# A change to a kernel

A Trainium2 kernel in raw Bass. Each change is traced through the code before it is run; then its result is given, and at the end why.

## The inputs

From the reference program:

~~~python
D_MODEL = 1024
BATCH = 1
SEQ = 256
DEPTH = 2
CHUNK = 64
EPS = 1e-6
HEAD_DIM = 64
ATTN_WIDTH = D_MODEL // 2
ATTN_HEADS = ATTN_WIDTH // HEAD_DIM
ROPE_DIM = HEAD_DIM // 4
ROPE_THETA = 500000.0
IDX_HEADS = 4
IDX_DIM = 64
IDX_SCALE = (IDX_DIM ** -0.5) * (IDX_HEADS ** -0.5)
TOPK_MAX = 256
QBLOCK = 64
CONV_WIDTH = D_MODEL // 2
CONV_GROUPS = 8
CONV_K = 3
N_BRANCH = 2
MLP_HIDDEN = 4 * D_MODEL
PROJ_SIZES = (ATTN_WIDTH, ATTN_WIDTH, ATTN_WIDTH, IDX_HEADS * IDX_DIM, IDX_DIM, IDX_HEADS,
              CONV_WIDTH, CONV_WIDTH, CONV_WIDTH, N_BRANCH * D_MODEL)
IN_COLS = sum(PROJ_SIZES)
DEPTH_2 = 1
N_HEADS_A = 8
N_KV_A = 2
GROUP_A = N_HEADS_A // N_KV_A
N_HEADS_B = 8
WINDOW = 128
WIN_BLOCK = 128
T5_BUCKETS = 32
T5_MAX_DIST = 128
GRID_W = 64
NA_ROWS = 8
NA_COLS = 16
PEER_HEADS = 8
PEER_KEYS = 128
N_EXPERTS = PEER_KEYS * PEER_KEYS
PEER_QDIM = 256
PEER_HALF = PEER_QDIM // 2
PEER_TOPK = 16
PEER_CHUNK = 128
NEG = -1e30
W_QA = N_HEADS_A * HEAD_DIM
def setup_inputs(seed=0):
    out = dict(first_inputs(seed))
    for name, value in second_inputs(seed + 1).items():
        if name != "x":
            out[name + "_2"] = value
    return out
def setup_inputs(seed=0):
    import zlib
    import numpy as np
    out = dict(_drawn_inputs(seed))
    spreads = {}
    factors = {'norm1_g_2': 4.387,
     'sink_a_2': 64.0,
     'out_norm_a_2': 58.667,
     'out_norm_b_2': 51.328,
     'final_g_2': 23.235,
     'norm2_g_2': 13.419}
    for name, (base, spread) in spreads.items():
        noise = np.random.default_rng([zlib.crc32(name.encode()), seed]).standard_normal(out[name].shape)
        drawn = base * np.exp(spread * noise) if base else spread * noise
        out[name] = __import__('jax').numpy.asarray(drawn.astype(out[name].dtype))
    for name, factor in factors.items():
        out[name] = (out[name] * factor).astype(out[name].dtype)
    return out
~~~

## The kernel

This version passes the check below. Parts that the changes do not touch are left out, as marked.

~~~python
import numpy as np
from contextlib import ExitStack
import concourse.bass as bass
from concourse import mybir
F32 = mybir.dt.float32
F32R = mybir.dt.float32r
U32 = mybir.dt.uint32
ALU = mybir.AluOpType
ACT = mybir.ActivationFunctionType
AX = mybir.AxisListType
ENG = mybir.EngineType
P = 128
T, D = 256, 1024
NT, KD = T // P, D // P
LAYERS = 2
H, DH = 8, 64
W = H * DH
KW = W // P
# ... lines 19 to 21 left out
TAPS = 3
HID = 4 * D
KH = HID // P
# ... lines 25 to 27 left out
GRID_W, NA_ROWS, NA_COLS = 64, 8, 16
ROWS = T // GRID_W
PH, PK, PT = 8, 128, 16
BIAS_W = T + P
T5_W = BIAS_W + P
NA_DR = 2 * ROWS - 1
# ... lines 34 to 37 left out
RING = 4
# ... lines 39 to 47 left out
class Line:
    def __init__(self, eng, sem):
        self.eng, self.sem, self.n, self.seen = eng, sem, 0, {}
    def wait(self, *marks):
        for mark in marks:
            if mark is None:
                continue
            sem, value = mark
            if isinstance(value, int):
                if self.seen.get(sem.name, 0) >= value:
                    continue
                self.seen[sem.name] = value
            self.eng.wait_ge(sem, value)
    def done(self, instruction):
        instruction.then_inc(self.sem, 1)
        self.n += 1
        return self.sem, self.n
    def go(self, marks, method, *args, **kw):
        self.wait(*marks)
        return self.done(method(*args, **kw))
    def restart(self):
        self.n, self.seen = 0, {}
def build(nc, stream, x_in, gains1, gains2, conv_w, b_ada, c_cols, kept_in, rope_in, na_mask_in,
          t5_in, t5_hot, rpb_pad, sinks, sub_keys, gain_out, out):
    ctx = ExitStack()
    with ctx:
        def sb(c, name, shape, dt=F32):
            return c.enter_context(nc.sbuf_tensor(name, shape, dt))
        def sem(name):
            return ctx.enter_context(nc.semaphore(name))
        t5_dram = nc.dram_tensor("t5_by_distance", [1, H * T5_W], F32, kind="Internal").ap()
        t5_rows = nc.dram_tensor("t5_rows", [P, H * T5_W], F32, kind="Internal").ap()
        rpb_rows = nc.dram_tensor("rpb_rows", [GRID_W, H * NA_DR * P], F32, kind="Internal").ap()
        x_dram = nc.dram_tensor("x_parked", [NT, P, D], F32, kind="Internal").ap()
        gate_dram = nc.dram_tensor("gate2_parked", [1, D], F32, kind="Internal").ap()
# ... lines 83 to 85 left out
        u_hi = sb(ctx, "u_hi", [P, KD, T], F32R)
        u_lo = sb(ctx, "u_lo", [P, KD, T], F32R)
        a_hi = sb(ctx, "a_hi", [P, 2, T], F32R)
        a_lo = sb(ctx, "a_lo", [P, 2, T], F32R)
# ... lines 90 to 95 stand in the diff
        s_split = sem("s_split")
# ... lines 97 to 106 stand in the diff
            "s_z", "s_chain", "s_ha", "s_hb", "s_g", "s_m", "s_ah", "s_al"))
# ... lines 108 to 116 stand in the diff
            nc.sync.dma_start(raw[:, s, :], stream[s]).then_inc(landed[s], 16)
        def load_piece(i, s):
            nc.sync.wait_ge(s_split, i * RING + (s + 1 - RING))
            nc.sync.dma_start(raw[:, s, :], stream[bass.ds(i * RING + s, 1), :, :].rearrange(
# ... lines 121 to 138 left out
        def next_piece(last=False):
# ... lines 140 to 148 left out
        def mm3(o, lh, ll, rh, rl, start, stop):
            M.matmul(o, lh, rh, start=start, stop=False, skip_group_check=True)
            M.matmul(o, lh, rl, start=False, stop=False, skip_group_check=True)
            return M.matmul(o, ll, rh, start=False, stop=stop, skip_group_check=True)
        def piece_b(o, rhs_hi, rhs_lo, kt=KD, parts=1, last=False):
# ... lines 154 to 160 left out
        def piece_a(o, lhs, ks, width, first, final):
            s = next_piece()
            for j, k in enumerate(ks):
                for tt in range(NT):
                    lh, ll = (u[:, k, tt * P:(tt + 1) * P] for u in lhs)
                    for n in range(width // 512):
                        col = j * width + n * 512
                        i = mm3(o[tt][n], lh, ll, w_hi[:, s, col:col + 512],
# ... lines 169 to 175 stand in the diff
        def restart_lines():
            nc.multi_engine_barrier(compute)
            for line in lines:
                line.eng.sem_clear(line.sem)
                line.restart()
            nc.multi_engine_barrier(compute)
            free.clear()
        def transposes(b, sources, marks):
            take(b)
            PE.wait(*marks)
            for j, src in enumerate(sources):
                i = M.transpose(bank[b][:, j * P:(j + 1) * P], src, ident)
            return PE.done(i)
        def split_bank(src, hi, lo, mark, extra=()):
            m = AC.go((mark, *extra), S.activation, hi, src, ACT.Copy)
            return VE.go((m, mark), V.tensor_tensor, lo, src, hi.bitcast(F32), ALU.subtract), m
        def inverse_root(ss, width, n):
            c = [ss[:, j, 0:n] for j in range(5)]
            m = VE.go(ss_marks, V.tensor_scalar, c[1], c[0], 1.0 / width, EPS, ALU.mult, ALU.add)
            m = VE.go((m,), V.reciprocal, c[2], c[1])
            m = AC.go((m,), S.activation, c[3], c[2], ACT.Sqrt)
            m = VE.go((m,), V.tensor_tensor, c[4], c[3], c[3], ALU.mult)
            m = VE.go((m,), V.tensor_tensor, c[4], c[4], c[1], ALU.mult)
            m = VE.go((m,), V.tensor_scalar, c[4], c[4], -0.5, 1.5, ALU.mult, ALU.add)
            return VE.go((m,), V.tensor_tensor, c[3], c[4], c[3], ALU.mult)
        def load_roots():
            AC.go((), S.activation, st[:, 9, 0:1], kept[:, 0:1], ACT.Sqrt)
        def row_scales(x, junk, marks):
            for tt in range(NT):
                for n in range(2):
# ... lines 206 to 216 stand in the diff
                    m = VE.go((r,), V.scalar_tensor_tensor, xn[:, tt, cols], x[:, tt, cols],
                              st[:, 3, tt:tt + 1], gain[:, cols], ALU.mult, ALU.mult)
                    if shift is not None:
                        m = VE.go((m,), V.tensor_tensor, xn[:, tt, cols], xn[:, tt, cols],
                                  shift[:, cols], ALU.add)
                    b = 6 + g % 2
                    t = transposes(b, [xn[:, tt, k * P:(k + 1) * P] for k in range(4 * g, 4 * g + 4)],
                                   (m,))
                    rows = slice(tt * P, (tt + 1) * P)
                    m1 = AC.go((t,), S.activation, u_hi[:, 4 * g:4 * g + 4, rows],
                               bank[b][:, :].rearrange("p (k n) -> p k n", k=4), ACT.Copy)
                    pending = (b, g, rows, m1, t)
# ... lines 229 to 234 stand in the diff
            dst = u_lo[:, 4 * g:4 * g + 4, rows]
            m = VE.go((m1, t), V.tensor_tensor, dst, bank[b][:, :].rearrange("p (k n) -> p k n", k=4),
                      u_hi[:, 4 * g:4 * g + 4, rows].bitcast(F32), ALU.subtract)
            free[b] = (m1, m)
            return m
        def add_to_x(x, mark):
            out_marks = [[None, None], [None, None]]
            load_roots()
            for tt in range(NT):
                for n in range(2):
                    b = 2 * tt + n
                    cols = x[:, tt, n * 512:(n + 1) * 512]
# ... lines 247 to 254 left out
        SAME_GROUP = [slice(h, h + 2) for h in range(0, H, 2)]
        SAME_PARITY = [slice(h, h + 3, 2) for h in (0, 1, 4, 5)]
        def attention(tt, nk, q, k, v, bias, bias_mark, buf, o, marks, pairs, sink=None):
# ... lines 258 to 274 stand in the diff
                m = VE.go((m,), V.tensor_reduce, nm, p[:, :, 0:nk], AX.X, ALU.max, negate=True)
            else:
                m = VE.go((m,), V.tensor_reduce, mx, p[:, :, 0:nk], AX.X, ALU.max)
# ... lines 278 to 283 left out
            for h in range(H):
                m1 = AC.go((m,), S.activation, p[:, h, 0:nk], p[:, h, 0:nk], ACT.Exp,
# ... lines 286 to 291 left out
            else:
                m = VE.go((m1,), V.reciprocal, ri, sm)
            yield
# ... lines 295 to 301 stand in the diff
                    src = bank[b][:, :].rearrange("p (h n) -> p h n", h=4)
                    if n % 2:
                        e1 = VE.go((t, buf.get("pt_free")), V.tensor_copy, dst, src)
# ... lines 305 to 307 left out
                    PE_marks = buf.setdefault("pt_marks", {})
                    PE_marks[n] = e1
                    n += 1
# ... lines 311 to 328 stand in the diff
                for _ in range(every):
                    next(side, None)
            for _ in side:
                pass
        ph1 = ctx.enter_context(ExitStack())
# ... lines 334 to 340 stand in the diff
        ph1a = ph1.enter_context(ExitStack())
        gains = sb(ph1a, "gains", [P, 2 * LAYERS, D])
        rope = sb(ph1a, "rope", [P, 2, 2 * T])
        turn = sb(ph1a, "turn", [P, P])
        cw_all = sb(ph1a, "cw_all", [P, LAYERS, KW * TAPS])
        cw = sb(ph1a, "cw", [P, KW, TAPS])
# ... lines 347 to 352 left out
        rot = sb(ph1a, "rot", [P, 2, 2 * T])
        cc = sb(ph1a, "cc", [P, 2, 2 * T])
        prod = sb(ph1a, "prod", [P, KW, T + TAPS - 1])
# ... lines 356 to 383 stand in the diff
            def main_part():
                take(4)
                m = piece_b([bank[4][:, 0:T]], *U)
# ... lines 387 to 432 left out
                for f in (0, 2):
# ... lines 434 to 443 left out
                    m2 = piece_b([bank[b][:, T:2 * T]], *U)
# ... lines 445 to 450 left out
                for f in range(0, 2 * KD, 2):
# ... lines 452 to 458 left out
                    free[b] = (m,)
                    got["gate"] = m
                    yield
# ... lines 462 to 468 stand in the diff
                m = VE.go((t, got.get(("rot", b))), V.tensor_tensor, r, bank[b][:, 0:n],
                          rope[:, 1, 0:n], ALU.mult)
                free[b] = (m,)
                m1 = VE.go((t, got[name, f]), V.tensor_tensor, d, d, rope[:, 0, 0:n], ALU.mult)
# ... lines 473 to 475 left out
            def side_part():
# ... lines 477 to 479 left out
                PE.wait(got["iwT"])
# ... lines 481 to 492 left out
                for tt in range(NT):
                    nk = (tt + 1) * P
                    PE.wait(got["iq", 0, "r"], got["ik", 0, "r"])
# ... lines 496 to 508 left out
                    for h in range(IH):
                        src = bank[b[h % 2]][:, (h // 2) * nk:(h // 2 + 1) * nk]
# ... lines 511 to 518 left out
                    src = sc
                    for r in range(TOPK // 8):
# ... lines 521 to 523 left out
                        src = dst
# ... lines 525 to 533 left out
                rope_of("k", kT, 2, 2, 6)
                yield
                rope_of("q", qT, 0, 2, 7)
# ... lines 537 to 542 stand in the diff
                    def rows(tensor, h, cols):
                        return tensor[(h % 2) * DH:(h % 2 + 1) * DH, h // 2, cols]
                    yield from attention(
# ... lines 546 to 553 left out
                    cols = slice(tt * P, (tt + 1) * P)
                    m2, m1 = split_bank(bank[7][:, :].rearrange("p (k n) -> p k n", k=KW),
# ... lines 556 to 560 left out
            u_read = (s_used, dyn(RING) + at["piece"])
            PE.wait(*got["o"], *got["y"])
            for g in range(KD // 2):
# ... lines 564 to 575 left out
                m1 = VE.go((mc,), V.tensor_tensor, rot[:, e, :], bank[pc][:, :], g1, ALU.mult)
                free[pc] = (m1,)
                m = VE.go((m, m1), V.tensor_tensor, cc[:, e, :], cc[:, e, :], rot[:, e, :], ALU.add)
                m2, m1 = split_bank(cc[:, e, :].rearrange("p (a n) -> p a n", a=2),
# ... lines 580 to 582 left out
                if g % 2:
                    PE.wait(m1, m2) if g == KD // 2 - 1 else None
            acc = acc_banks()
# ... lines 586 to 593 stand in the diff
                if not first:
                    nc.tensor.wait_ge(s_act, (tile - 2) * 3 + 1)
                m = piece_b([bank[4 + q][:, 0:T]], *U)
# ... lines 597 to 599 left out
                nc.scalar.activation(relu[:, q, :], bank[4 + q][:, 0:T], ACT.Relu).then_inc(s_relu, 1)
                nc.vector.wait_ge(s_relu, tile + 1)
                nc.vector.tensor_tensor(relu[:, q, :], relu[:, q, :], bank[4 + q][:, 0:T],
                                        ALU.mult).then_inc(s_act, 1)
# ... lines 604 to 606 left out
                nc.vector.tensor_copy(a_hi[:, q, :], relu[:, q, :]).then_inc(s_act, 1)
# ... lines 608 to 637 left out
        at["quads"], at["piece"] = 0, LAYERS * N_LAYER
        restart_lines()
        ph1a.close()
# ... lines 641 to 652 stand in the diff
        kaT, vaT = sb(ph1b, "kaT", [P, T]), sb(ph1b, "vaT", [P, T])
# ... lines 654 to 703 stand in the diff
                if k < KD - 1:
                    yield
            for n in range(2):
                cols = ada[:, g, n * 512:(n + 1) * 512]
                mm = VE.go((m, (s_bada, 16)), V.tensor_tensor, cols, cols, bank[b[n]][:, :], ALU.add)
# ... lines 709 to 729 stand in the diff
            for n, (dst, f, parts, name) in enumerate(plan):
                b = 4 + n % 2
                take(b)
# ... lines 733 to 747 left out
            for tt in range(NT):
                mv = AC.go((m,), S.activation, v_sb[:, tt, :], bank[4 + tt][:, :], ACT.Copy)
                free[4 + tt] = (mv,)
# ... lines 751 to 778 stand in the diff
                i = M.transpose(bank[7][:, tt * P:(tt + 1) * P], vaT[:, tt * P:(tt + 1) * P], ident)
            t = PE.done(i)
# ... lines 781 to 813 stand in the diff
        last = m
        x_marks = [[None, None], [None, None]]
        load_roots()
        for tt in range(NT):
# ... lines 818 to 834 stand in the diff
        GROUP = 4
        rows_a = sb(ctx, "rows_a", [P, 2, GROUP, P])
        rows_b = sb(ctx, "rows_b", [P, 2, GROUP, FIRST])
# ... lines 838 to 854 left out
        AC.wait((s_park, 32))
        VE.wait((s_park, 32))
# ... lines 857 to 866 left out
        PE.wait(m, (s_sk, 16))
# ... lines 868 to 879 left out
        VE.wait(m)
        CH = Line(nc.vector, s_chain)
# ... lines 882 to 947 left out
        with nc.Fori(0, PH, engines=compute) as h:
# ... lines 949 to 959 left out
        def weigh():
# ... lines 961 to 970 left out
            PE.wait(m)
# ... lines 972 to 985 left out
        AC.wait(scores_read)
        weave(ups2(), weigh())
        AC.wait(got["sel"])
        VE.wait(got["sel"])
# ... lines 990 to 999 left out
        def maps(q, g, done, cols, ahead=True):
# ... lines 1001 to 1003 left out
            M.wait_ge(s_ha, g + (done + 1))
# ... lines 1005 to 1008 left out
        def apply(q, g, done, cols):
            n = cols.stop - cols.start
            V.wait_ge(s_g, g + (done + 1))
            zt = byt[:, bass.ds(g * GROUP, GROUP), cols]
            V.tensor_tensor(zt, zt, bank[6 + q][:, 0:GROUP * n].rearrange("p (t j) -> p t j", t=GROUP),
                            ALU.mult).then_inc(s_m, 1)
# ... lines 1015 to 1047 left out
        def expert_down(q, tile, first=False, last=False, more=True):
# ... lines 1049 to 1051 left out
            M.wait_ge(s_al, tile + 1)
# ... lines 1053 to 1088 left out
        xr = Z[:, 0:NT * D].rearrange("p (t n) -> p t n", t=NT)
        g2, gf = Z[:, NT * D:(NT + 1) * D], Z[:, (NT + 1) * D:(NT + 2) * D]
        yo = Z[:, (NT + 2) * D:(2 * NT + 2) * D].rearrange("p (t n) -> p t n", t=NT)
        S.dma_start(xr, x_dram.rearrange("t p d -> p t d")).then_inc(s_back, 16)
        S.dma_start(g2, gate_dram.partition_broadcast(P).rearrange("p a n -> p (a n)")).then_inc(s_back, 16)
        S.dma_start(gf, gain_out.partition_broadcast(P).rearrange("p a n -> p (a n)")).then_inc(s_back, 16)
# ... lines 1095 to 1098 left out
        VE.wait((s_back, 48))
        S.wait_ge(s_back, 48)
        load_roots()
        marks = [[None, None], [None, None]]
        for tt in range(NT):
            for n in range(2):
                cols = slice(n * 512, (n + 1) * 512)
                m1 = VE.go((m,), V.tensor_tensor, yo[:, tt, cols], bank[2 * tt + n][:, :], g2[:, cols],
# ... lines 1107 to 1113 stand in the diff
                m1 = VE.go((m,), V.scalar_tensor_tensor, yo[:, tt, cols], xr[:, tt, cols],
                           st[:, 3, tt:tt + 1], gf[:, cols], ALU.mult, ALU.mult)
                nc.sync.wait_ge(*m1)
                nc.sync.dma_start(out[tt * P:(tt + 1) * P, cols], yo[:, tt, cols]).then_inc(s_out, 16)
        nc.sync.wait_ge(s_out, 16 * NT * 2)
def pieces_b(w):
    k, f = w.shape[0] // P, w.shape[1] // P
    return w.reshape(k, P, f, P).transpose(2, 1, 0, 3).reshape(f, P, k * P)
def pieces_b4(w):
    return w.reshape(KW, P, KD // 2, 2, P).transpose(2, 1, 3, 0, 4).reshape(KD // 2, P, PIECE)
def pieces_a(w):
    return w.reshape(-1, P, w.shape[1])
def pieces_v(w):
    return w.reshape(KD // 2, 2, P, W).transpose(0, 2, 1, 3).reshape(KD // 2, P, PIECE)
def interleaved(up, down):
    order = [up[0], up[1]]
# ... lines 1130 to 1132 left out
def weight_stream(a):
    parts = []
    cuts = np.cumsum([W, W, W, IH * DH, DH, IH, W, W, W, 2 * D])
    for l in range(LAYERS):
# ... lines 1137 to 1140 left out
        parts += [cc[0:2], ch[0:2], cc[2:4], ch[2:4], pieces_b(cb), pieces_b(g)]
        pair = np.stack([pieces_b4(a["w_attn_out"][l]), pieces_b4(a["w_conv_out"][l])], 1)
        parts += [pair.reshape(-1, P, PIECE), pieces_a(a["w_mix_out"][l]),
                  interleaved(pieces_b(a["w_mlp_up"][l]), pieces_a(a["w_mlp_down"][l]))]
# ... lines 1145 to 1152 stand in the diff
    return np.concatenate(parts + [u, v])
def kept_table():
    row = np.arange(P, dtype=np.float32)
    return np.concatenate([np.eye(P, dtype=np.float32), np.tile(row, (P, 1)),
                           np.tile(row[:PT], (P, 1))], 1)
def rope_table():
# ... lines 1159 to 1163 left out
    turn = np.zeros((P, P), np.float32)
# ... lines 1165 to 1179 left out
    hot = np.zeros((DH, T5_W), np.float32)
    inside = n <= WINDOW
    hot[bucket[inside], np.arange(T5_W)[inside]] = 1.0
# ... lines 1183 to 1193 left out
    t5 = np.zeros((DH, H), np.float32)
# ... lines 1195 to 1224 left out
~~~

## The check

Each version is built for the chip and then run in the instruction-level simulator with its race detector on. The run must end, and the outputs must be finite and agree with the reference within bounds. A version can fail by a data race, a semaphore race, a deadlock, NaN or inf, wrong values, a read of memory that it has not written, or a refusal by the build. The simulator fills memory that was never written with NaN and refuses most reads of bytes that still belong to an earlier tile.

## Change 1, to the kernel above

~~~diff
--- before.py
+++ after.py
@@ -90,6 +90,9 @@
         kept = sb(ctx, "kept", [P, 2 * P + PT])
         ident, iota, iota16 = kept[:, 0:P], kept[:, P:2 * P], kept[:, 2 * P:2 * P + PT]
         st = sb(ctx, "st", [P, 10, NT])
+        c_col, c_tmp = sb(ctx, "c_col", [P, KD]), sb(ctx, "c_tmp", [P, 2, KD])
+        c_hi, c_lo = sb(ctx, "c_hi", [P, KD], F32R), sb(ctx, "c_lo", [P, KD], F32R)
+        c_col = c_col[:, :]
         bank = [ctx.enter_context(nc.psum_tensor(f"bank{i}", [P, 512], F32)) for i in range(8)]
         landed = [sem(f"landed{i}") for i in range(RING)]
         s_hi = sem("s_hi")
@@ -97,10 +100,12 @@
         s_used = sem("s_used")
         s_relu = sem("s_relu")
         s_act = sem("s_act")
-        s_kept, s_x, s_gain, s_cw, s_rope, s_c = (sem(n) for n in (
-            "s_kept", "s_x", "s_gain", "s_cw", "s_rope", "s_c"))
+        s_kept, s_gain0, s_gain, s_cw, s_rope, s_c = (sem(n) for n in (
+            "s_kept", "s_gain0", "s_gain", "s_cw", "s_rope", "s_c"))
         s_t5, s_t5w, s_t5b, s_na, s_gain2, s_bada, s_sink, s_naw, s_sk = (sem(n) for n in (
             "s_t5", "s_t5w", "s_t5b", "s_na", "s_gain2", "s_bada", "s_sink", "s_naw", "s_sk"))
+        s_x = [sem(f"s_x{i}") for i in range(2 * NT)]
+        s_t5c = sem("s_t5c")
         s_park, s_back, s_out = sem("s_park"), sem("s_back"), sem("s_out")
         s_d = sem("s_d")
         s_z, s_chain, s_ha, s_hb, s_g, s_m, s_ah, s_al = (sem(n) for n in (
@@ -108,9 +113,8 @@
         PE = Line(nc.tensor, sem("s_pe"))
         AC = Line(nc.scalar, sem("s_ac"))
         VE = Line(nc.vector, sem("s_ve"))
-        PO = Line(nc.gpsimd, sem("s_po"))
-        lines = (PE, AC, VE, PO)
-        compute = bass.OrderedEngineSet([ENG.PE, ENG.Activation, ENG.DVE, ENG.Pool])
+        lines = (PE, AC, VE)
+        compute = bass.OrderedEngineSet([ENG.PE, ENG.Activation, ENG.DVE])
         V, S, M, G = nc.vector, nc.scalar, nc.tensor, nc.gpsimd
         nc.sync.dma_start(kept[:, :], kept_in).then_inc(s_kept, 16)
         for s in range(RING):
@@ -169,7 +173,10 @@
                                 w_lo[:, s, col:col + 512], first and j == 0,
                                 final and j == len(ks) - 1)
             return used(i)
-        ss_marks, norm_late = [], []
+        def run(steps):
+            for _ in steps:
+                pass
+        ss_marks, norm_late, scales = [], [], []
         free = {}
         def take(i):
             PE.wait(*free.get(i, ()))
@@ -206,11 +213,16 @@
                     cols = slice(n * 512, (n + 1) * 512)
                     m = AC.go((marks[tt][n],), S.activation, junk[:, tt, cols], x[:, tt, cols],
                               ACT.Square, accum_out=st[:, 5 + n, tt:tt + 1])
+                yield
             m = VE.go((m,), V.tensor_tensor, st[:, 0, :], st[:, 5, :], st[:, 6, :], ALU.add)
             ss_marks[:] = [m]
-            return inverse_root(st, D, NT)
+            scales[:] = [inverse_root(st, D, NT)]
+            yield
         def norm_to_u(x, xn, gain, marks, shift=None):
-            r = row_scales(x, xn, marks)
+            yield from row_scales(x, xn, marks)
+            yield from scaled_to_u(x, xn, gain, shift)
+        def scaled_to_u(x, xn, gain, shift=None):
+            r = scales[0]
             for tt in range(NT):
                 for g in range(KD // 4):
                     cols = slice(g * 512, (g + 1) * 512)
@@ -229,6 +241,7 @@
                     if norm_late:
                         lower(*norm_late.pop())
                     norm_late.append(pending)
+                    yield
             m2 = lower(*norm_late.pop())
             PE.wait(m1, m2)
         def lower(b, g, rows, m1, t):
@@ -258,17 +271,18 @@
             p, pt = buf["p"], buf["pt"]
             mx, nm, sm, ri, es = (buf["rows"][:, j, :] for j in range(5))
             for hp in range(H // 2):
-                take(hp)
+                sbank = buf["score_banks"][hp]
+                take(sbank)
                 PE.wait(*marks)
                 for e, h in enumerate(range(H)[pairs[hp]]):
-                    i = M.matmul(bank[hp][:, e * nk:(e + 1) * nk], q(h), k(h), start=True, stop=True,
+                    i = M.matmul(bank[sbank][:, e * nk:(e + 1) * nk], q(h), k(h), start=True, stop=True,
                                  skip_group_check=True)
                 m = PE.done(i)
                 m = VE.go((m, *bias_mark, buf.get("p_free")), V.scalar_tensor_tensor,
                           p[:, pairs[hp], 0:nk],
-                          bank[hp][:, 0:2 * nk].rearrange("p (a n) -> p a n", a=2),
+                          bank[sbank][:, 0:2 * nk].rearrange("p (a n) -> p a n", a=2),
                           DH ** -0.5, bias(pairs[hp]), ALU.mult, ALU.add)
-                free[hp] = (m,)
+                free[sbank] = (m,)
                 if hp % 2:
                     yield
             if sink is None:
@@ -295,7 +309,7 @@
             n = 0
             for kt in range(nk // P):
                 for g in range(2):
-                    b = 6 + n % 2
+                    b = buf["turn_banks"][n % 2]
                     t = transposes(b, [p[:, h, kt * P:(kt + 1) * P] for h in range(4 * g, 4 * g + 4)],
                                    (m1,))
                     dst = pt[:, kt, 4 * g:4 * g + 4, :]
@@ -311,18 +325,19 @@
                 yield
             buf["p_free"] = t
             PE.wait(*buf["pt_marks"].values())
-            take(6)
+            b = buf["turn_banks"][0]
+            take(b)
             for h in range(H):
                 for kt in range(nk // P):
-                    i = M.matmul(bank[6][:, h * DH:(h + 1) * DH], pt[:, kt, h, :], v(kt, h),
+                    i = M.matmul(bank[b][:, h * DH:(h + 1) * DH], pt[:, kt, h, :], v(kt, h),
                                  start=kt == 0, stop=kt == nk // P - 1, skip_group_check=True)
             t = PE.done(i)
             buf["pt_free"] = t
             yield
             m = VE.go((t, m), V.tensor_tensor, o.rearrange("p (h d) -> p h d", h=H),
-                      bank[6][:, :].rearrange("p (h d) -> p h d", h=H),
+                      bank[b][:, :].rearrange("p (h d) -> p h d", h=H),
                       ri.unsqueeze(2).to_broadcast([P, H, DH]), ALU.mult)
-            free[6] = (m,)
+            free[b] = (m,)
             buf["done"] = m
         def weave(main, side, every=1):
             for n, _ in enumerate(main):
@@ -334,7 +349,7 @@
         x = sb(ph1, "x", [P, NT, D])
         xn = sb(ph1, "xn", [P, NT, D])
         buf = {"p": sb(ph1, "p", [P, H, T]), "pt": sb(ph1, "pt", [P, NT, H, P]),
-               "rows": sb(ph1, "rows", [P, 5, H])}
+               "rows": sb(ph1, "rows", [P, 5, H]), "score_banks": (0, 1, 2, 3), "turn_banks": (6, 7)}
         o_sb = sb(ph1, "o_sb", [P, NT, W])
         qT, kT = sb(ph1, "qT", [P, KW, T]), sb(ph1, "kT", [P, KW, T])
         v_sb = sb(ph1, "v_sb", [P, NT, W])
@@ -356,28 +371,48 @@
         yc = sb(ph1a, "yc", [P, KW, T])
         o_hi, o_lo = sb(ph1a, "o_hi", [P, KW, T], F32R), sb(ph1a, "o_lo", [P, KW, T], F32R)
         y_hi, y_lo = sb(ph1a, "y_hi", [P, KW, T], F32R), sb(ph1a, "y_lo", [P, KW, T], F32R)
-        relu = sb(ph1a, "relu", [P, 2, T])
-        S.dma_start(x[:, :, :], x_in.rearrange("(t p) d -> p t d", p=P)).then_inc(s_x, 16)
-        S.dma_start(gains[:, :, :], gains1.partition_broadcast(P)).then_inc(s_gain, 16)
-        S.dma_start(rope[:, :, :].rearrange("p a n -> p (a n)"), rope_in[:, 0:4 * T]).then_inc(s_rope, 16)
-        S.dma_start(turn[:, :], rope_in[:, 4 * T:4 * T + P]).then_inc(s_rope, 16)
-        S.dma_start(cw_all[:, :, :], conv_w).then_inc(s_cw, 16)
-        for e in (nc.vector, nc.tensor, nc.scalar, nc.gpsimd):
-            e.wait_ge(s_kept, 16)
-            e.wait_ge(s_x, 16)
-            e.wait_ge(s_gain, 16)
-            e.wait_ge(s_rope, 32)
-            e.wait_ge(s_cw, 16)
+        relu = qT[:, 0:2, :]
+        for tt in range(NT):
+            for n in range(2):
+                cols = slice(n * 512, (n + 1) * 512)
+                S.dma_start(x[:, tt, cols], x_in[tt * P:(tt + 1) * P, cols]).then_inc(s_x[2 * tt + n], 16)
+        S.dma_start(gains[:, 0, :], gains1[0:1, :].partition_broadcast(P).rearrange("p a n -> p (a n)")
+                    ).then_inc(s_gain0, 16)
+        hot = buf["p"][0:DH, 0:2, :].rearrange("p a n -> p (a n)")
+        t5 = buf["p"][0:DH, 2, 0:H]
+        t5_row = buf["p"][0:H, 3:5, :].rearrange("p a n -> p (a n)")
+        G.dma_start(hot, t5_hot).then_inc(s_t5, 16)
+        G.dma_start(t5, t5_in).then_inc(s_t5, 16)
+        G.dma_start(c_col, c_cols).then_inc(s_c, 16)
+        G.dma_start(rope[:, :, :].rearrange("p a n -> p (a n)"), rope_in[:, 0:4 * T]).then_inc(s_rope, 16)
+        G.dma_start(turn[:, :], rope_in[:, 4 * T:4 * T + P]).then_inc(s_rope, 16)
+        G.dma_start(cw_all[:, :, :], conv_w).then_inc(s_cw, 16)
+        G.dma_start(gains[:, 1:, :], gains1[1:, :].partition_broadcast(P)).then_inc(s_gain, 16)
         nc.vector.memset(prod[:, :, 0:TAPS - 1], 0.0)
+        t = PE.go(((s_t5, 32),), M.matmul, bank[7][0:H, :], t5, hot, start=True, stop=True)
+        V.wait_ge(*t)
+        V.tensor_copy(t5_row, bank[7][0:H, :]).then_inc(s_t5c, 1)
+        G.dma_start(rpb_rows, rpb_pad.partition_broadcast(GRID_W).rearrange("p a n -> p (a n)")
+                    ).then_inc(s_naw, 16)
+        G.wait_ge(s_t5c, 1)
+        G.dma_start(t5_dram.rearrange("a (h n) -> (a h) n", h=H), t5_row).then_inc(s_t5w, 16)
+        G.wait_ge(s_t5w, 16)
+        G.dma_start(t5_rows, t5_dram.partition_broadcast(P).rearrange("p a n -> p (a n)")).then_inc(s_t5w, 16)
+        m = AC.go(((s_c, 16),), S.activation, c_tmp[:, 0, :], c_col, ACT.Sigmoid)
+        m = VE.go((m, (s_c, 16)), V.tensor_tensor, c_tmp[:, 1, :], c_tmp[:, 0, :], c_col, ALU.mult)
+        split_bank(c_tmp[:, 1, :], c_hi[:, :], c_lo[:, :], m)
         for c in range(AHEAD):
             split(c)
         with nc.Fori(0, LAYERS, engines=compute) as layer:
             at["quads"] = layer * (N_LAYER // RING)
             restart_lines()
             buf.pop("p_free", None), buf.pop("pt_free", None)
-            none = [[None, None], [None, None]]
-            norm_to_u(x, xn, gains[:, bass.ds(layer * 1, 1), :].rearrange("p a n -> p (a n)"), none)
-            cw_m = VE.go((), V.tensor_copy, cw[:, :, :].rearrange("p a b -> p (a b)"),
+            AC.wait((s_kept, 16))
+            PE.wait((s_kept, 16))
+            VE.wait((s_gain0, 16), *[(x_sem, 16) for x_sem in s_x])
+            none = [[(x_sem, 16) for x_sem in s_x[2 * tt:2 * tt + 2]] for tt in range(NT)]
+            run(norm_to_u(x, xn, gains[:, bass.ds(layer * 1, 1), :].rearrange("p a n -> p (a n)"), none))
+            cw_m = VE.go(((s_cw, 16),), V.tensor_copy, cw[:, :, :].rearrange("p a b -> p (a b)"),
                          cw_all[:, bass.ds(layer * 1, 1), :].rearrange("p a n -> p (a n)"))
             U = (u_hi, u_lo)
             got = {}
@@ -462,7 +497,8 @@
             def rope_of(name, dst, f, parts, b):
                 n = parts * T
                 d = dst[:, :] if name == "ik" else dst[:, f:f + 2, :].rearrange("p a n -> p (a n)")
-                PE.wait(got[name, f])
+                PE.wait(got[name, f], (s_rope, 32))
+                VE.wait((s_rope, 32))
                 take(b)
                 t = PE.done(M.matmul(bank[b][:, 0:n], turn[:, :], d, start=True, stop=True))
                 r = rot[:, b - 6, 0:n]
@@ -537,6 +573,7 @@
                 yield
                 rope_of("q", qT, 2, 2, 6)
                 yield
+                VE.wait((s_t5w, 16))
                 ready = [got[n, f, "r"] for n in "qk" for f in (0, 2)] + [got["v"]]
                 for tt in range(NT):
                     nk = (tt + 1) * P
@@ -586,8 +623,9 @@
             for k in range(KD):
                 m = piece_a(acc, U, (k,), D, k == 0, k == KD - 1)
             m = add_to_x(x, m)
-            norm_to_u(x, xn, gains[:, bass.ds(layer * 1 + LAYERS, 1), :].rearrange("p a n -> p (a n)"),
-                      m)
+            VE.wait((s_gain, 16))
+            run(norm_to_u(x, xn, gains[:, bass.ds(layer * 1 + LAYERS, 1), :].rearrange(
+                "p a n -> p (a n)"), m))
             acc = acc_banks()
             take(4), take(5)
             def up(q, tile, first=False):
@@ -641,12 +679,6 @@
         ph1b = ph1.enter_context(ExitStack())
         gains_b = sb(ph1b, "gains_b", [P, 4, D])
         ada = sb(ph1b, "ada", [P, 6, D])
-        ccol = sb(ph1b, "ccol", [P, 3, KD])
-        c_rep = xn[:, 0, :].rearrange("p (k n) -> p k n", k=KD)
-        c_hi, c_lo = sb(ph1b, "c_hi", [P, KD, P], F32R), sb(ph1b, "c_lo", [P, KD, P], F32R)
-        t5 = sb(ph1b, "t5", [DH, H])
-        hot = sb(ph1b, "hot", [DH, T5_W])
-        t5_row = sb(ph1b, "t5_row", [H, T5_W])
         bias_a, bias_b = sb(ph1b, "bias_a", [P, H, BIAS_W]), sb(ph1b, "bias_b", [P, H, BIAS_W])
         na_mask = sb(ph1b, "na_mask", [P, GRID_W])
         sink = sb(ph1b, "sink", [P, H])
@@ -654,50 +686,33 @@
         va = sb(ph1b, "va", [P, NT, P])
         qbT = sb(ph1b, "qbT", [P, KW, T])
         ob_sb = sb(ph1b, "ob_sb", [P, NT, W])
-        S.dma_start(ccol[:, 0, :], c_cols).then_inc(s_c, 16)
-        S.dma_start(ada[:, :, :], b_ada.partition_broadcast(P)).then_inc(s_bada, 16)
-        S.dma_start(gains_b[:, :, :], gains2.partition_broadcast(P)).then_inc(s_gain2, 16)
-        S.dma_start(t5[:, :], t5_in).then_inc(s_t5, 16)
-        S.dma_start(hot[:, :], t5_hot).then_inc(s_t5, 16)
-        S.dma_start(na_mask[:, :], na_mask_in).then_inc(s_na, 16)
-        S.dma_start(sink[:, :], sinks.partition_broadcast(P)).then_inc(s_sink, 16)
-        S.dma_start(rpb_rows, rpb_pad.partition_broadcast(GRID_W).rearrange("p a n -> p (a n)")
-                    ).then_inc(s_naw, 16)
-        S.wait_ge(s_naw, 16)
+        p2, rows2 = sb(ph1b, "p2", [P, H, T]), sb(ph1b, "rows2", [P, 5, H])
+        junk = sb(ph1b, "junk", [P, 2, W])
+        G.wait_ge(s_relu, (LAYERS - 1) * KH + 1)
+        G.wait_ge(s_naw, 16)
+        G.wait_ge(s_t5w, 32)
+        G.dma_start(gains_b[:, :, :], gains2.partition_broadcast(P)).then_inc(s_gain2, 16)
+        G.dma_start(ada[:, :, :], b_ada.partition_broadcast(P)).then_inc(s_bada, 16)
+        G.dma_start(bias_a[:, :, :], bass.AP(tensor=t5_rows.tensor, offset=P - 1,
+                                             ap=[[H * T5_W - 1, P], [T5_W, H], [1, BIAS_W]])
+                    ).then_inc(s_t5b, 16)
+        G.dma_start(na_mask[:, :], na_mask_in).then_inc(s_na, 16)
+        G.dma_start(sink[:, :], sinks.partition_broadcast(P)).then_inc(s_sink, 16)
         row = H * NA_DR * P
         for half in range(2):
             for h in range(H):
-                S.dma_start(
+                G.dma_start(
                     bias_b[half * GRID_W:(half + 1) * GRID_W, h, :].rearrange("p (q c) -> p q c", c=GRID_W),
                     bass.AP(tensor=rpb_rows.tensor, offset=(h * NA_DR + 1 - half) * P + GRID_W - 1,
                             ap=[[row - 1, GRID_W], [P, BIAS_W // GRID_W], [1, GRID_W]])).then_inc(s_na, 16)
-        m = AC.go(((s_c, 16),), S.activation, ccol[:, 1, :], ccol[:, 0, :], ACT.Sigmoid)
-        m = VE.go((m, (s_c, 16)), V.tensor_tensor, ccol[:, 2, :], ccol[:, 1, :], ccol[:, 0, :], ALU.mult)
-        m = VE.go((m,), V.tensor_copy, c_rep[:, :, :], ccol[:, 2, :].unsqueeze(2).to_broadcast([P, KD, P]))
-        c_marks = split_bank(c_rep[:, :, :], c_hi[:, :, :], c_lo[:, :, :], m)
-        PE.wait((s_t5, 32))
-        t = PE.done(M.matmul(bank[7][0:H, :], t5[:, :], hot[:, :], start=True, stop=True))
-        m = VE.go((t,), V.tensor_copy, t5_row[:, :], bank[7][0:H, :])
-        free[7] = (m,)
-        AC.wait(m)
-        S.dma_start(t5_dram.rearrange("a (h n) -> (a h) n", h=H), t5_row[:, :]).then_inc(s_t5w, 16)
-        S.wait_ge(s_t5w, 16)
-        S.dma_start(t5_rows, t5_dram.partition_broadcast(P).rearrange("p a n -> p (a n)")).then_inc(s_t5w, 16)
-        S.wait_ge(s_t5w, 32)
-        S.dma_start(bias_a[:, :, :], bass.AP(tensor=t5_rows.tensor, offset=P - 1,
-                                             ap=[[H * T5_W - 1, P], [T5_W, H], [1, BIAS_W]])
-                    ).then_inc(s_t5b, 16)
-        bb = bias_b[:, :, :].rearrange("p h (q c) -> p (h q) c", c=GRID_W)
-        nb_mark = VE.go(((s_na, 16 * (1 + 2 * H)),), V.tensor_tensor, bb, bb,
-                        na_mask[:, :].unsqueeze(1).to_broadcast([P, H * BIAS_W // GRID_W, GRID_W]), ALU.add)
         def ada_group(g):
-            PE.wait(*c_marks)
             b = (4, 5)
             take(b[0]), take(b[1])
             for k in range(KD):
                 s = next_piece()
                 for n in range(2):
-                    i = mm3(bank[b[n]][:, :], c_hi[:, k, :], c_lo[:, k, :],
+                    i = mm3(bank[b[n]][:, :], c_hi[:, k:k + 1].to_broadcast([P, P]),
+                            c_lo[:, k:k + 1].to_broadcast([P, P]),
                             w_hi[:, s, n * 512:(n + 1) * 512], w_lo[:, s, n * 512:(n + 1) * 512],
                             k == 0, k == KD - 1)
                 m = used(i)
@@ -709,21 +724,36 @@
                 free[b[n]] = (mm,)
             got["ada", g] = mm
             yield
-        AC.wait(*c_marks)
-        m = row_scales(x, xn, none)
-        for tt in range(NT):
-            x_mark = VE.go((m, (s_gain2, 16)), V.scalar_tensor_tensor, x[:, tt, :], x[:, tt, :],
-                           st[:, 3, tt:tt + 1], gains_b[:, 0, :], ALU.mult, ALU.mult)
         got = {}
-        for g in range(2):
-            for _ in ada_group(g):
-                pass
-        m = VE.go((got["ada", 1], (s_gain2, 16)), V.scalar_tensor_tensor, ada[:, 1, :], ada[:, 1, :], 1.0,
-                  gains_b[:, 1, :], ALU.add, ALU.mult)
-        VE.wait(m)
-        norm_to_u(x, xn, ada[:, 1, :], [[x_mark] * 2] * 2, ada[:, 0, :])
+        def first_norms():
+            none = [[None, None], [None, None]]
+            yield from row_scales(x, xn, none)
+            for tt in range(NT):
+                m = VE.go((scales[0], (s_gain2, 16)), V.scalar_tensor_tensor, x[:, tt, :], x[:, tt, :],
+                          st[:, 3, tt:tt + 1], gains_b[:, 0, :], ALU.mult, ALU.mult)
+                got["x", tt] = m
+                yield
+            yield from row_scales(x, xn, [[got["x", tt]] * 2 for tt in range(NT)])
+        def next_norm():
+            m = VE.go((got["ada", 1], (s_gain2, 16)), V.scalar_tensor_tensor, ada[:, 1, :],
+                      ada[:, 1, :], 1.0, gains_b[:, 1, :], ALU.add, ALU.mult)
+            VE.wait(m)
+            yield from scaled_to_u(x, xn, ada[:, 1, :], ada[:, 0, :])
+            bb = bias_b[:, :, :].rearrange("p h (q c) -> p (h q) c", c=GRID_W)
+            got["bias_b"] = VE.go(
+                ((s_na, 16 * (1 + 2 * H)),), V.tensor_tensor, bb, bb,
+                na_mask[:, :].unsqueeze(1).to_broadcast([P, H * BIAS_W // GRID_W, GRID_W]), ALU.add)
+        def ada_groups(*groups):
+            for g in groups:
+                yield from ada_group(g)
+        weave(ada_groups(0, 1), first_norms())
+        weave(ada_groups(2), next_norm())
         U = (u_hi, u_lo)
         buf.pop("p_free", None), buf.pop("pt_free", None)
+        buf2 = {"p": p2, "pt": xn[:, :, :].rearrange("p t (h n) -> p t h n", h=H), "rows": rows2,
+                "score_banks": (2, 3, 2, 3), "turn_banks": (7, 2)}
+        buf["score_banks"], buf["turn_banks"] = (0, 1, 0, 1), (6, 0)
+        LAG = 2
         def main2():
             plan = [(kaT, None, 1, "ka"), (qT, 0, 2, "qa"), (qT, 2, 2, "qa"), (vaT, None, 1, "va"),
                     (kT, 0, 2, "kb"), (kT, 2, 2, "kb"), (qbT, 0, 2, "qb"), (qbT, 2, 2, "qb")]
@@ -751,28 +781,27 @@
             got["vb"] = mv
             got["u_read"] = m
             yield
-            for g in range(2, 6):
-                yield from ada_group(g)
-        def mixed(tt, src, k0, cols):
-            m = AC.go((buf["done"],), S.activation, xn[:, tt, 0:W], src[:, tt, :], ACT.Square,
-                      accum_out=st[:, 0, 0:1])
+            yield from ada_groups(3, 4)
+        def mixed(tt, src, k0, cols, buf, c):
+            sst = st[:, :, c:c + 1]
+            m = AC.go((buf["done"],), S.activation, junk[:, c, :], src[:, tt, :], ACT.Square,
+                      accum_out=sst[:, 0, :])
             ss_marks[:] = [m]
-            m = inverse_root(st, W, 1)
+            m = inverse_root(sst, W, 1)
             yield
             m = VE.go((m, (s_gain2, 16)), V.scalar_tensor_tensor, src[:, tt, :], src[:, tt, :],
-                      st[:, 3, 0:1], gains_b[:, 3, cols], ALU.mult, ALU.mult)
-            yield
-            t = transposes(7, [src[:, tt, k * P:(k + 1) * P] for k in range(KW)], (m,))
+                      sst[:, 3, :], gains_b[:, 3, cols], ALU.mult, ALU.mult)
+            yield
+            b = buf["turn_banks"][0]
+            t = transposes(b, [src[:, tt, k * P:(k + 1) * P] for k in range(KW)], (m,))
             rows = slice(tt * P, (tt + 1) * P)
-            m2, m1 = split_bank(bank[7][:, :].rearrange("p (k n) -> p k n", k=KW),
+            m2, m1 = split_bank(bank[b][:, :].rearrange("p (k n) -> p k n", k=KW),
                                 u_hi[:, k0:k0 + KW, rows], u_lo[:, k0:k0 + KW, rows], t,
                                 (got["u_read"],))
-            free[7] = (m1, m2)
-            got["mix"] = (m1, m2)
-            yield
-        def side2():
-            for _ in range(7):
-                yield
+            free[b] = (m1, m2)
+            got.setdefault("mix", []).append((m1, m2))
+            yield
+        def va_part():
             take(7)
             PE.wait(got["va"])
             for tt in range(NT):
@@ -781,33 +810,46 @@
             va_mark = VE.go((t,), V.tensor_copy, va[:, :, :].rearrange("p a n -> p (a n)"),
                             bank[7][:, 0:NT * P])
             free[7] = (va_mark,)
-            def bias_of(table, tt):
-                return lambda heads: table[:, heads, P * (1 - tt):P * (1 - tt) + T]
-            for tt in range(NT):
-                yield from attention(
-                    tt, T,
-                    lambda h: qT[(h // 4) * DH:(h // 4 + 1) * DH, h % 4, tt * P:(tt + 1) * P],
-                    lambda h: kaT[(h // 4) * DH:(h // 4 + 1) * DH, :],
-                    lambda kt, h: va[:, kt, (h // 4) * DH:(h // 4 + 1) * DH],
-                    bias_of(bias_a, tt), ((s_t5b, 16),), buf, o_sb[:, tt, :],
-                    (got["qa"], got["ka"], va_mark), SAME_GROUP, sink[:, :])
-                yield
-                while "u_read" not in got:
-                    yield
-                yield from mixed(tt, o_sb, 0, slice(0, W))
-            for tt in range(NT):
-                yield from attention(
-                    tt, T,
-                    lambda h: qbT[(h % 2) * DH:(h % 2 + 1) * DH, h // 2, tt * P:(tt + 1) * P],
-                    lambda h: kT[(h % 2) * DH:(h % 2 + 1) * DH, h // 2, :],
-                    lambda kt, h: v_sb[:, kt, h * DH:(h + 1) * DH],
-                    bias_of(bias_b, tt), (nb_mark,), buf, ob_sb[:, tt, :],
-                    (got["qb"], got["kb"], got["vb"]), SAME_PARITY)
-                yield
-                yield from mixed(tt, ob_sb, KW, slice(W, 2 * W))
+            got["vat"] = va_mark
+        def bias_of(table, tt):
+            return lambda heads: table[:, heads, P * (1 - tt):P * (1 - tt) + T]
+        def chain(tt, buf):
+            yield from attention(
+                tt, T,
+                lambda h: qT[(h // 4) * DH:(h // 4 + 1) * DH, h % 4, tt * P:(tt + 1) * P],
+                lambda h: kaT[(h // 4) * DH:(h // 4 + 1) * DH, :],
+                lambda kt, h: va[:, kt, (h // 4) * DH:(h // 4 + 1) * DH],
+                bias_of(bias_a, tt), ((s_t5b, 16),), buf, o_sb[:, tt, :],
+                (got["qa"], got["ka"], got["vat"]), SAME_GROUP, sink[:, :])
+            yield
+            while "u_read" not in got:
+                yield
+            yield from mixed(tt, o_sb, 0, slice(0, W), buf, tt)
+            yield from attention(
+                tt, T,
+                lambda h: qbT[(h % 2) * DH:(h % 2 + 1) * DH, h // 2, tt * P:(tt + 1) * P],
+                lambda h: kT[(h % 2) * DH:(h % 2 + 1) * DH, h // 2, :],
+                lambda kt, h: v_sb[:, kt, h * DH:(h + 1) * DH],
+                bias_of(bias_b, tt), (got["bias_b"],), buf, ob_sb[:, tt, :],
+                (got["qb"], got["kb"], got["vb"]), SAME_PARITY)
+            yield
+            yield from mixed(tt, ob_sb, KW, slice(W, 2 * W), buf, tt)
+        def side2():
+            for _ in range(7):
+                yield
+            va_part()
+            chains = [chain(0, buf), chain(1, buf2)]
+            for n in range(1000):
+                for c in range(2):
+                    if c == 0 or n >= LAG:
+                        if chains[c] is not None and next(chains[c], "end") == "end":
+                            chains[c] = None
+                if chains == [None, None]:
+                    return
+                yield
         VE.wait((s_sink, 16))
         weave(main2(), side2())
-        PE.wait(*got["mix"])
+        PE.wait(*(m for marks in got["mix"] for m in marks))
         acc = acc_banks()
         for k in range(KD):
             m = piece_a(acc, U, (k,), D, k == 0, k == KD - 1)
@@ -818,17 +860,21 @@
             for n in range(2):
                 cols = slice(n * 512, (n + 1) * 512)
                 b = 2 * tt + n
-                m = VE.go((last, got["ada", 5]), V.tensor_tensor, xn[:, tt, cols], bank[b][:, :],
+                m = VE.go((last, got["ada", 4]), V.tensor_tensor, xn[:, tt, cols], bank[b][:, :],
                           ada[:, 2, cols], ALU.mult)
                 free[b] = (m,)
                 m = VE.go((m,), V.tensor_tensor, x[:, tt, cols], x[:, tt, cols], xn[:, tt, cols], ALU.add)
                 x_marks[tt][n] = m
-        AC.wait(m, got["ada", 5])
+        AC.wait(m)
         S.dma_start(x_dram.rearrange("t p d -> p t d"), x[:, :, :]).then_inc(s_park, 16)
+        def second_norm():
+            m = VE.go((), V.scalar_tensor_tensor, ada[:, 4, :], ada[:, 4, :], 1.0, gains_b[:, 2, :],
+                      ALU.add, ALU.mult)
+            VE.wait(m)
+            yield from norm_to_u(x, xn, ada[:, 4, :], x_marks, ada[:, 3, :])
+        weave(ada_groups(5), second_norm())
+        AC.wait((s_bada, 16), got["ada", 5])
         S.dma_start(gate_dram, ada[0:1, 5, :]).then_inc(s_park, 16)
-        m = VE.go((m,), V.scalar_tensor_tensor, ada[:, 4, :], ada[:, 4, :], 1.0, gains_b[:, 2, :],
-                  ALU.add, ALU.mult)
-        norm_to_u(x, xn, ada[:, 4, :], x_marks, ada[:, 3, :])
         ph1.close()
         Z = sb(ctx, "Z", [P, PK * T])
         sel = sb(ctx, "sel", [P, 3, T])
@@ -1107,7 +1153,8 @@
                            ALU.mult)
                 marks[tt][n] = VE.go((m1,), V.tensor_tensor, xr[:, tt, cols], xr[:, tt, cols],
                                      yo[:, tt, cols], ALU.add)
-        m = row_scales(xr, yo, marks)
+        run(row_scales(xr, yo, marks))
+        m = scales[0]
         for tt in range(NT):
             for n in range(2):
                 cols = slice(n * 512, (n + 1) * 512)
@@ -1145,8 +1192,8 @@
     ada = a["w_ada_2"][0].reshape(KD, P, 6, D).transpose(2, 0, 1, 3)
     qa, ka, va, qb, kb, vb = np.split(a["w_in_2"][0], np.cumsum([W, P, P, W, W]), axis=1)
     qa = qa.reshape(D, 2, KW, DH).transpose(0, 2, 1, 3).reshape(D, W)
-    parts += [ada[0:2].reshape(-1, P, D), pieces_b(ka), pieces_b(qa), pieces_b(va), pieces_b(kb), pieces_b(qb),
-              pieces_v(vb), ada[2:6].reshape(-1, P, D), pieces_a(a["w_out_2"][0]),
+    parts += [ada[0:3].reshape(-1, P, D), pieces_b(ka), pieces_b(qa), pieces_b(va), pieces_b(kb), pieces_b(qb),
+              pieces_v(vb), ada[3:5].reshape(-1, P, D), pieces_a(a["w_out_2"][0]), ada[5],
               pieces_b(a["w_query_2"][0])]
     u = a["u_experts_2"][0].reshape(PK, PK, KD, P).transpose(1, 3, 2, 0).reshape(PK, P, PIECE)
     v = a["v_experts_2"][0].reshape(PK, P, D).transpose(1, 0, 2)
~~~

### Trace

1. Hunks in order.
- `c_col`, `c_tmp`, `c_hi`, `c_lo` become small ctx buffers.
- `s_x` becomes four semaphores; `s_gain0` and `s_t5c` are new.
- `PO` leaves `lines`, and Pool leaves `compute`.
- `row_scales`, `norm_to_u` and `scaled_to_u` become generators, with the result in `scales`.
- `attention` takes its banks from `buf["score_banks"]` and `buf["turn_banks"]`.
- `relu` becomes `qT[:, 0:2, :]`.
- Loads move to Pool; the T5 table is built before the loop in `buf["p"]` and bank 7.
- Waits move into the layer body.
- The ph1b loads move to Pool behind `s_relu`.
- The ada matmuls broadcast one column.
- The norms are woven with ada groups.
- Two attention chains run on `buf` and `buf2`.
- Ada group 5 moves behind `w_out`, and the weight stream is reordered.

2. T5 preamble. T5_W = 256+128+128 = 512. `hot` is p rows 0-1, [64,512]; `t5` is row 2, [64,8]; `t5_row` is rows 3-4, [8,512]. These are disjoint. The matmul waits `(s_t5, 32)`, the full sum of both DMAs. The output is 8 partitions by 512 fp32, one bank. `V.wait_ge(*t)` precedes the copy, which raises `s_t5c`; Pool waits 1 and stores, waits `s_t5w` 16, then broadcasts to 32. Could attention overwrite `t5_row` during its store? `VE.wait((s_t5w, 16))` stands before the layer attention, whose first write to p is on VE. Lines 477-533 are left out; no printed line there touches p.

3. Preamble counters. `PE.go`, `AC.go`, `VE.go` raise the line semaphores before the loop. `restart_lines()` at the top of the body puts a barrier, clear, barrier, and resets `n` and `seen`. The final `c_lo` subtract has no explicit waiter. The same holds for the last residual add that `add_to_x` leaves before the next trip's barrier, so the barrier's handling of engine completion is relied on rather than visible. `c_hi` and `c_lo` are first read by PE after that barrier and the later ones.

4. Initial loads. x arrives in four DMAs, each on its own semaphore. AC meets them through `none`, and VE waits all four plus `s_gain0`. In trip 0 VE reads `gains[:, 0]`, which `s_gain0` covers; the second norm reads index 2 after `VE.wait((s_gain, 16))`. Trip 1 reads index 1, already covered by that wait in trip 0. `cw_all` waits `s_cw`. `turn` is read by PE and `rope` by VE, each after 32. `ident` is read by PE after `s_kept`, and AC's `load_roots` also follows it. A VE read of `kept` comes after AC's statistics, or after a barrier.

5. Pool runs ahead. Can it write ph1b over live ph1a bytes? `G.wait_ge(s_relu, (LAYERS - 1) * KH + 1)` is 33, with KH = 32. Does the count accumulate over layers? `restart_lines` clears only the three line semaphores, and `nc.vector.wait_ge(s_relu, tile + 1)` uses a running tile; the definition of tile is left out. Increment 33 is then the first Relu of layer 1, whose matmul follows `PE.wait(m1, m2)` of the second norm. All reads of `gains`, `rope`, `cw`, `rot`, `cc`, `o_hi`, `y_hi` come before it. The one ph1a buffer used later, `relu`, has moved into `qT`, which lives in ph1. Its previous readers, the layer's attention matmuls, are upstream of the mixing; its next writer follows a barrier.

6. Pool's own order. Pool waits `s_naw` 16 and `s_t5w` 32 before reading the two DRAM row tables, so the DMAs are ordered by completion, as the Trainium skill's DMA page demands. `s_na` receives one mask plus 16 halves: 17 times 16, equal to `16 * (1 + 2 * H)`.

7. Space in ph1b. Removed: 8192+96+32+2048+2048 = 12416 bytes per partition. Added: p2 8192, rows2 160, junk 4096, ctx 160, in all 12608. Growth is 192. Taking three 16 KiB ring buffers for lines 83-85 (left out), ctx is 70960, ph1 49312, ph1b 89536: 209808. The SBUF page gives about 208 KiB usable, so about 3,000 remain. The expert phase grows by 160 bytes; its total cannot be formed from the printed lines.

8. Ada operand. `c_hi[:, k:k + 1].to_broadcast([P, P])` is a stationary operand with a zero step. The partition dimension stays dim 0. Every output row then equals c times the weights, as with the copied `c_rep`. The tensor page's weight-load step range of -1023 to 1024 includes 0; an explicit statement for float32r is not there.

9. Stream order. Python calls `next_piece` for ada 0,1, then 2, then ka, qa, va, kb, qb, vb, then 3,4, then `w_out`, then 5, then the query. The arrays are `ada[0:3]`, those pieces, `ada[3:5]`, `w_out`, `ada[5]`, query. `ada[5]` is [8,128,1024], a legal concatenation member. Counts are unchanged.

10. First weave. `first_norms` writes statistics, scales x in place after `scales[0]`, then squares again after `got["x", tt]`. `next_norm` needs `got["ada", 1]`, available because the first weave finishes. Ada groups use banks 4,5 and transposes 6,7. The u writes do not collide, since ada reads `c_hi`, `c_lo`, `w_hi` and `w_lo`, not u.

11. Two chains. Chain 0 uses banks 0,1,6; chain 1 uses 2,3,7; main2 uses 4,5. Scores for hp = 0..3 go to 0,1,0,1: the third takes bank 0 after `free[sbank] = (m,)` from VE. Transposes alternate 6,0,6,0 for n = 0..3, and PV uses 6. The release lines 305-307 are left out; `b` is the variable they can name. Is `buf2["pt"]`, which is xn, still being transposed for u? The AC and VE evacuations waited on those transposes, and both engines precede the new writes. Statistics use column c of `st` and `junk[:, c, :]`; `ss_marks` is set and consumed without a yield between. `got["mix"]` collects all four pairs and PE waits every one. `u_read` gates each overwrite of u.

12. Generator timing. Chain 0 begins after seven empty steps, at the former start, and chain 1 two later. `bias_b` marks exist from `next_norm`. The second attention's `got["qb"]`, `got["kb"]`, `got["vb"]` are looked up after `u_read` exists, which is set after `vb`. Stale `pt_marks` keys 0..3 are all overwritten at nk = 256. The yielded None never equals "end".

13. Tail. Residual adds wait ada 4, covering ada 2. x is parked after `AC.wait(m)`. The second norm reads ada 3,4, while group 5 fills row 5 through banks 4,5; the gate store follows `got["ada", 5]`. `s_park` sums to 32, matching both waits before Z. The final `scales[0]` replaces the old return.

14. Weighing. No step reached a failure. The riskiest access is Pool loading ph1b while layer 1's MLP runs, closed by `G.wait_ge(s_relu, (LAYERS - 1) * KH + 1)` together with `relu = qT[:, 0:2, :]`. Remaining doubt is in left-out index code, the zero-step weights and the tight space. The forecast is a pass.

Verdict before the run: it passes the check (chance of passing: 75 in 100).

### Result

The version passed the check.

## Why change 1 passed

A near version failed with a data race:

~~~text
RaceCondition: Single-core race (core 0)
READ(ada) without proper synchronization with prior op WRITE(ada) that updates s_bada to 16, but this READ only waited on s_bada >= 0. Both are SDMA packets (numbered per (queue, engine) ring, over the whole run, in the order their producers registered them): prior is packets on SWDGE queue 0 (qPoolDynamic) engines 0,1,2,3,4,5,6,7,8,9,10,11,12,13,14,15 (#11 on engine 0); current is packets on SWDGE queue 0 (qPoolDynamic) engines 0,1,2,3,4,5,6,7,8,9,10,11,12,13,14,15 (#31 on engine 0): the two DMAs spray these bytes over their engines differently (or the simulator does not know which engine mov [cut]
[cut]
~~~

From that version to this one (the hunks that bear on the fault; 7 others are left out):

~~~diff
--- before.py
+++ after.py
@@ -869,6 +874,6 @@
             yield from norm_to_u(x, xn, ada[:, 4, :], x_marks, ada[:, 3, :])
         weave(ada_groups(5), second_norm())
-        G.wait_ge(*got["ada", 5])
-        G.dma_start(gate_dram, ada[0:1, 5, :]).then_inc(s_park, 16)
+        AC.wait((s_bada, 16), got["ada", 5])
+        S.dma_start(gate_dram, ada[0:1, 5, :]).then_inc(s_park, 16)
         ph1.close()
         Z = sb(ctx, "Z", [P, PK * T])
~~~

The place where the near version broke is the parked gate row. `ada` is filled by a Pool DMA, `G.dma_start(ada[:, :, :], b_ada.partition_broadcast(P)).then_inc(s_bada, 16)`, and row 5 is later read by another DMA into `gate_dram`. This version keeps it right with `AC.wait((s_bada, 16), got["ada", 5])` before `S.dma_start(gate_dram, ada[0:1, 5, :])`.

The near version issued that store from Pool after only `G.wait_ge(*got["ada", 5])`. The message names a READ of `ada`, both DMAs on `qPoolDynamic`, prior WRITE updating `s_bada` to 16, and a reader that waited for `s_bada >= 0`. The store is the only DMA read of `ada` printed, and in the near version it is on Pool's queue, as the message's reader is.

The rule comes from the message: for these two DMAs the checker demanded that the reader wait for the load's completion, and sharing a queue did not count, because the two spray these bytes over their engines differently (or the simulator does not know which engine moves them). The DMA page agrees that one queue does not order two DMAs.

In the code VE waited `(s_bada, 16)` before its adds into `ada`, and Pool waited the value of VE's mark; but Pool is outside `compute`, so `restart_lines` does not hold it, and that wait is already met by layer 1's higher count of the same semaphore, before the clear. So nothing of `s_bada` reached Pool, as the message says, and the store could run before VE's adds into row 5. The starting kernel's printed lines had no direct wait either; there `S`, whose engine is in `compute`, issued both load and store and waited VE's mark.

The trace in hindsight. The forecast was right. No step fails on the code, but step 8 leans on a step range that the tensor page gives as a condition of fast weight load, which excludes fp32, and not of weight loads in general. Step 13 is the nearest to the deciding line but stops short: "the gate store follows `got["ada", 5]`" is true, yet it does not say that the engine which waits for that mark, AC's, takes part in the barriers of `restart_lines`. Step 14 named Pool's early ph1b loads as the riskiest access, a different one.

The sums in step 7 recount to 12416 removed, 12608 added and 209808 in all, with the three ring buffers assumed from left-out lines. Step 2 rested partly on left-out lines, step 5 on the left-out `tile` and step 11 on the left-out releases. The pass settles, for the build and simulator only, the space, the zero-step weights and the barrier question of step 3.

To carry over. When a DMA store of a buffer that another DMA filled is moved to a different issuing engine and waits the mark of a compute engine, check that the new issuer takes part in the barriers around each clear of that mark's semaphore, or is otherwise ordered after the clear; else an earlier, higher count can meet its wait.
